# A change to a kernel

A Trainium2 kernel in raw Bass. Each change is traced through the code before it is run; then its result is given, and at the end why.

## The inputs

From the reference program:

~~~python
D_MODEL = 1024
BATCH = 1
SEQ = 512
DEPTH = 1
DEC_BATCH = 8
DEC_SEQ = 4
PAST_LEN = 2048
PAGE_SIZE = 128
HEAD_DIM = 64
RWKV_HEADS = D_MODEL // (2 * HEAD_DIM)
C_A = RWKV_HEADS * HEAD_DIM
R_DECAY = 32
R_ICLR = 32
R_GATE = 96
RW_IN = 3 * C_A + R_DECAY + R_ICLR + R_GATE
NSA_HEADS = D_MODEL // (2 * HEAD_DIM)
NSA_KV_HEADS = 2
NSA_GROUP = NSA_HEADS // NSA_KV_HEADS
C_B = NSA_HEADS * HEAD_DIM
KV_W = 2 * NSA_KV_HEADS * HEAD_DIM
CMP_LEN = 32
CMP_STRIDE = 16
CMP_RATIO = CMP_LEN // CMP_STRIDE
CMP_HIDDEN = HEAD_DIM
SEL_BLOCK = 64
N_SEL = 16
WINDOW = 512
Q_BLOCK = 64
OFF_Q = RW_IN
OFF_KVC = OFF_Q + C_B
OFF_KVS = OFF_KVC + KV_W
OFF_KVW = OFF_KVS + KV_W
OFF_NG = OFF_KVW + KV_W
OFF_MG = OFF_NG + 3 * NSA_HEADS
N_IN = OFF_MG + 2 * D_MODEL
N_GROUPS = 4
EXPERTS_PER_GROUP = 8
N_EXPERTS = N_GROUPS * EXPERTS_PER_GROUP
TOP_K = 2
D_EXPERT = D_MODEL // 2
MOE_BLOCK = 128
RMS_EPS = 1e-6
GN_EPS = 64e-5
NEG_INF = -1e30
FORCE_SCORE = 1e6
F32 = jnp.float32
~~~

The reference program's inputs, by name, type and shape:

~~~text
x_prompt: float32 [1, 512, 1024]
x_sample: float32 [8, 4, 1024]
cache_cmp_kv: float32 [1, 160, 128, 2, 2, 64]
cache_slc_kv: float32 [1, 160, 128, 2, 2, 64]
cache_win_kv: float32 [1, 8, 512, 2, 2, 64]
state_wkv: float32 [1, 8, 8, 64, 64]
state_shift: float32 [1, 8, 1696]
page_table: int32 [8, 16]
norm1: float32 [1, 1024]
w_in: float32 [1, 1024, 5048]
mu_shift: float32 [1, 1696]
w0: float32 [1, 512]
w_decay_up: float32 [1, 32, 512]
a0: float32 [1, 512]
w_iclr_up: float32 [1, 32, 512]
w_gate_up: float32 [1, 96, 512]
k_k: float32 [1, 512]
k_a: float32 [1, 512]
r_k: float32 [1, 8, 64]
ln_x_w: float32 [1, 512]
ln_x_b: float32 [1, 512]
q_norm: float32 [1, 64]
kc_norm: float32 [1, 64]
ks_norm: float32 [1, 64]
kw_norm: float32 [1, 64]
cmp_pe_k: float32 [1, 32, 64]
cmp_w1_k: float32 [1, 32, 64, 64]
cmp_b1_k: float32 [1, 64]
cmp_w2_k: float32 [1, 64, 64]
cmp_pe_v: float32 [1, 32, 64]
cmp_w1_v: float32 [1, 32, 64, 64]
cmp_b1_v: float32 [1, 64]
cmp_w2_v: float32 [1, 64, 64]
w_branch_a: float32 [1, 512, 1024]
w_branch_b: float32 [1, 512, 1024]
w_out: float32 [1, 1024, 1024]
norm2: float32 [1, 1024]
w_route_group: float32 [1, 1024, 4]
b_route_group: float32 [1, 4]
w_route_expert: float32 [1, 1024, 32]
b_route_expert: float32 [1, 32]
w_exp_gate: float32 [1, 32, 1024, 512]
w_exp_up: float32 [1, 32, 1024, 512]
w_exp_down: float32 [1, 32, 512, 1024]
~~~

## The kernel

This version passes the check below. Parts that the changes do not touch are left out, as marked.

~~~python
from contextlib import ExitStack
import concourse.bass as bass
from concourse import mybir
import numpy as np
F32 = mybir.dt.float32
F32R = mybir.dt.float32r
I32 = mybir.dt.int32
U32 = mybir.dt.uint32
ALU = mybir.AluOpType
ACT = mybir.ActivationFunctionType
AX_X = mybir.AxisListType.X
P = 128
D = 1024
KC = D // P
TPR, NB, TS = 512, 8, 4
TSM = NB * TS
T = TPR + TSM
TH = T // 2
HD = 64
RW_IN = 1696
CH = 64
NCH = TPR // CH + 1
TP = NCH * CH
LV = 5
# ... lines 25 to 29 left out
NE, CAP = 32, 64
# ... lines 31 to 36 left out
def shape_constants():
# ... lines 38 to 43 left out
    s, t = p[:, None] % CH, np.arange(CH)[None, :]
    for name, same in (("p", np.ones((P, CH), bool)), ("s", s // TS == t // TS)):
        c["gram_" + name] = np.concatenate([(s < t) & same, (s <= t) & same], 1)
        c["lvl0_" + name] = np.concatenate([(t < s) & (t // 2 == s // 2) & same, (s < t) & (t // 2 == s // 2) & same], 1)
    c["eye2"] = (s == t)
    lv = []
    for l in range(1, LV + 1):
        b = 2 ** l
        lv.append((s // (2 * b) == t // (2 * b)) & (s // b % 2 == 0) & (t // b % 2 == 1))
    c["levels"] = np.concatenate(lv, 1)
    tok = np.arange(T)
    start = np.where(tok < TPR, tok % CH == 0, tok % TS == 0)
    c["restart"] = np.repeat((~start)[None, :], P, 0)
    c["seq"] = ((p % CH)[:, None] // TS == np.arange(NB)[None, :])
# ... lines 58 to 61 left out
    nb = np.arange(TSM)
# ... lines 63 to 70 left out
    c["rowtok"] = np.concatenate([(p[:, None] < TSM) & (p[:, None] // TS == 4 * h + b4[None, :]) & (p[:, None] % TS == st[None, :]) for h in range(2)], 1)
# ... lines 72 to 94 left out
        self.eng, self.sem, self.n = eng, sem, 0
# ... lines 96 to 99 left out
def in_halves(ps):
    return ps.rearrange("p (b n) -> p b n", b=2)[:, :, 0:TH]
def two(ap):
    return ap.rearrange("p (b n) -> p b n", b=2)
def project_inputs(nc, io, PS, sem, cst, z):
    with ExitStack() as ctx:
        def t(name, shape, dt=F32):
            return ctx.enter_context(nc.sbuf_tensor(name, shape, dt))
# ... lines 108 to 122 left out
        for s, (kind, width) in enumerate(slabs):
            if kind == "T" and width == 512:
                units += [(s, "T", 128 * j, 128, 4 * s + j) for j in range(4)]
            elif kind == "T":
                units += [(s, "T", 0, 64, 12), (s, "T", 64, 96, 13)]
            else:
                units += [(s, kind, i, min(P, T - i * P), width) for i in range(5)]
# ... lines 130 to 146 left out
        with nc.Block() as block:
            @block.sync
            def _(sp):
                sp.dma_start(cst[:], io["consts"]).then_inc(cst_in, 16)
                for i in range(2):
                    cs = slice(i * KC // 2, (i + 1) * KC // 2)
# ... lines 153 to 165 left out
            def _(pool):
                nc.gpsimd.memset(z[:, 12:14, :], 0.0).then_inc(zeroed, 1)
                n_st = [0] * NEV
                for k, (s, kind, i, rows, width) in enumerate(tok_units):
                    e = k % NEV
                    pool.wait_ge(normed, k + 1)
                    r = slice(i * P, i * P + rows)
                    if kind == "q":
                        pool.dma_start(io["q_dram"][r, :], ev[0:rows, e, :]).then_inc(stored[e], 16)
                    elif kind == "kvcs":
# ... lines 176 to 181 left out
                    n_st[e] += 16 if kind == "q" else 32
# ... lines 183 to 187 left out
            def _(pe):
                pe.wait_ge(cst_in, 16)
                for c in range(KC):
                    pe.wait_ge(squared, c + 1)
                    o = slice(c * 128, c * 128 + 128)
                    nc.tensor.matmul(PS[:, 3072:3584], cst["ones"], sq[:, c, 0:512], start=(c == 0), stop=(c == KC - 1))
                    last = nc.tensor.matmul(PS[:, 3584:3584 + TSM], cst["ones"], sq[:, c, 512:T],
                                            start=(c == 0), stop=(c == KC - 1))
                last.then_inc(sumsq, 1)
                for i, (s, kind, a, m, b) in enumerate(units):
# ... lines 198 to 200 left out
                    if kind == "T":
# ... lines 202 to 218 left out
            def _(act):
# ... lines 220 to 229 left out
                for i, (s, kind, a, m, b) in enumerate(units):
                    if kind == "T":
                        if i % 2 == 0:
                            act.wait_ge(mm_done, i + 1)
                            nc.scalar.activation(two(z[0:m, b, 0:T]), unit_psum(i), ACT.Copy).then_inc(evac_act, 1)
# ... lines 235 to 239 left out
                    if kind == "kvwg":
                        nc.scalar.activation(gate[0:m, k % NEV, :], unit_psum(i)[:, 256:280], ACT.Sigmoid).then_inc(gated, 1)
                        nc.scalar.activation(ev[0:m, k % NEV, 0:256], unit_psum(i)[:, 0:256], ACT.Copy).then_inc(evac_act, 1)
                    else:
                        nc.scalar.activation(ev[0:m, k % NEV, :], unit_psum(i), ACT.Copy).then_inc(evac_act, 1)
# ... lines 245 to 248 left out
            def _(dve):
                link = Chain(dve, dchain)
                dve.wait_ge(sumsq, 1)
                link(nc.vector.tensor_scalar(rstd[:], PS[:, 3072:3072 + T], 1.0 / D, RMS_EPS, ALU.mult, ALU.add))
# ... lines 253 to 259 left out
                    nc.vector.scalar_tensor_tensor(out=hT[:, c, :], in0=xT[:, c, :], scalar=io["P"]("norm1", c),
                                                   in1=rstd[:], op0=ALU.mult, op1=ALU.mult).then_inc(h_ready, 1)
                dve.wait_ge(zeroed, 1)
                for i, (s, kind, a, m, b) in enumerate(units):
                    if kind == "T" and i % 2 == 1:
                        dve.wait_ge(mm_done, i + 1)
                        nc.vector.tensor_copy(two(z[0:m, b, 0:T]), unit_psum(i)).then_inc(evac_dve, 1)
                for k, (s, kind, i, m, width) in enumerate(tok_units):
                    nh, lo, g = {"q": (8, 0, 0), "kvcs": (2, 256, 1), "kvwg": (2, 0, 2)}[kind]
# ... lines 269 to 273 left out
                    link(nc.vector.tensor_scalar(ssh[0:m, 0:nh], ssh[0:m, 0:nh], 1.0 / HD, RMS_EPS, ALU.mult, ALU.add))
# ... lines 275 to 277 left out
                    link(nc.vector.tensor_tensor(v, v, ssh[0:m, 0:nh].unsqueeze(2).to_broadcast([m, nh, HD]), ALU.mult))
                    nc.vector.tensor_tensor(v, v, gains[0:m, g, :].unsqueeze(1).to_broadcast([m, nh, HD]),
                                            ALU.mult).then_inc(normed, 1)
def rwkv(nc, io, PS, sem, cst, z):
    Pm = io["P"]
    with ExitStack() as ctx:
        def t(name, shape, dt=F32):
            return ctx.enter_context(nc.sbuf_tensor(name, shape, dt))
# ... lines 286 to 291 left out
        AR = t("r_AR", [P, 4, 2, TP])
        BK = t("r_BK", [P, 4, 2, TP])
# ... lines 294 to 298 left out
        wgu = t("r_wgu", [96, 512])
        shift = t("r_shift", [P, 14, NB])
        wc = t("r_wc", [P, 4, NCH - 1 + NB])
# ... lines 302 to 311 stand in the diff
        S = t("r_S", [P, 4, HD])
        Yt = io["Yt"] = t("r_Y", [P, NCH, 4, HD])
        S0 = E3[:, :, 0:512].rearrange("p a (b i) -> p a b i", b=NB)
        SAT = t("r_SAT", [P, 4, 2, CH])
# ... lines 316 to 318 left out
        st1, st2 = t("r_st1", [P, NCH * 4]), t("r_st2", [P, NCH * 4])
        par_in, lora_w, s0_in = sem("r_par_in"), sem("r_lora_w"), sem("r_s0_in")
        mixed, lora_in, lora_mm = sem("r_mixed"), sem("r_lora_in"), sem("r_lora_mm")
        lora_out, kk2_ready, kk_mm, kk_used = sem("r_lora_out"), sem("r_kk2"), sem("r_kkmm"), sem("r_kkused")
# ... lines 323 to 329 stand in the diff
                                                   sem("r_sf_out"))
        gn_ready, back_mm, back_out, oa_ready, out_dma = (sem("r_gn"), sem("r_back_mm"), sem("r_back_out"),
                                                          sem("r_oa"), sem("r_out_dma"))
# ... lines 333 to 336 left out
        tok_mm = sem("r_tok_mm")
# ... lines 338 to 340 left out
        dchain, achain, s_init = sem("r_dchain"), sem("r_achain"), sem("r_s_init")
        def wide(k):
            return PS[:, (k % 4) * 1024:(k % 4) * 1024 + T]
        def mmT(k, m, lhsT, rhs):
            nc.tensor.matmul(wide(k)[0:m, 0:512], lhsT, rhs[:, 0:512], start=True, stop=True)
            return nc.tensor.matmul(wide(k)[0:m, 512:T], lhsT, rhs[:, 512:T], start=True, stop=True)
# ... lines 347 to 362 stand in the diff
                return ap.rearrange("p (n two b) -> p n two b", two=2, b=b)[:, :, odd, :]
            return ap.rearrange("p a (n two b) -> p a n two b", two=2, b=b)[:, :, :, odd, :]
        def packed(ap, l):
            b = 2 ** (l + 1)
            return ap.rearrange("p (n b) -> p n b", b=b) if len(ap.shape) == 2 else ap.rearrange("p a (n b) -> p a n b", b=b)
        def xl(l):
            return slice(l * CH, (l + 1) * CH)
        with nc.Block() as block:
            @block.sync
            def _(sp):
# ... lines 373 to 379 left out
                sp.wait_ge(s_out, NCH - 1)
# ... lines 381 to 397 left out
            def _(pool):
# ... lines 399 to 401 left out
                cs = slice(8, 12)
                shift_rows(G_, link, cs)
                mu = Pm("mu", 8, 4).unsqueeze(2).to_broadcast([P, 4, T])
                link(G_.tensor_tensor(zm[:, cs, 0:T], zm[:, cs, 0:T], mu, ALU.mult))
                link(G_.tensor_tensor(zm[:, cs, 0:T], zm[:, cs, 0:T], z[:, cs, 0:T], ALU.add))
                pool.sem_inc(v_mixed, 1)
                link(G_.memset(zm[:, :, T:TP], 0.0))
                for tile in (BK, AR):
# ... lines 410 to 412 left out
                link(G_.memset(SAT[:], 0.0))
                link(G_.memset(S[:], 0.0))
                pool.sem_inc(s_init, 1)
# ... lines 416 to 418 left out
                for at, end, n in ((0, TPR, CH), (TPR, T, TS)):
# ... lines 420 to 425 left out
            def _(dve):
                link = Chain(dve, dchain)
                V = nc.vector
                def bc(ap, shape):
                    return ap.to_broadcast(shape)
# ... lines 431 to 434 left out
                for cs in (slice(12, 14), slice(4, 8), slice(0, 4)):
                    shift_rows(V, link, cs)
                    for c in range(cs.start, cs.stop):
                        V.scalar_tensor_tensor(out=zm[:, c, 0:T], in0=zm[:, c, 0:T], scalar=Pm("mu", c), in1=z[:, c, 0:T],
                                               op0=ALU.mult, op1=ALU.add).then_inc(mix_done, 1)
# ... lines 440 to 449 left out
                for c in range(4):
                    link(V.tensor_tensor_scan(L[:, c, 0:T], cst["restart"], lw[:, c, 0:T], 0.0, ALU.mult, ALU.add))
# ... lines 452 to 462 left out
                for c in range(4):
                    link(V.tensor_scalar(a_[:, c, 0:T], a_[:, c, 0:T], 1.0, Pm("k_a", c), ALU.subtract, ALU.mult))
                    link(V.scalar_tensor_tensor(out=k_[:, c, 0:T], in0=a_[:, c, 0:T], scalar=1.0, in1=k_[:, c, 0:T],
                                                op0=ALU.add, op1=ALU.mult))
                dve.wait_ge(exps, 1)
                link(V.scalar_tensor_tensor(out=AR[:, :, 0, 0:T], in0=kk[:, :, 0:T], scalar=-1.0, in1=KD[:, :, 0:T],
                                            op0=ALU.mult, op1=ALU.mult))
                dve.wait_ge(exps, 2)
                link(V.tensor_tensor(AR[:, :, 1, 0:T], r_[:, :, 0:T], BD[:, :, 0:T], ALU.mult))
                dve.wait_ge(exps, 3)
                link(V.tensor_tensor(BK[:, :, 0, 0:T], kka[:, :, 0:T], E3[:, :, 0:T], ALU.mult))
                link(V.tensor_tensor(BK[:, :, 1, 0:T], k_[:, :, 0:T], E3[:, :, 0:T], ALU.mult))
# ... lines 475 to 482 left out
                for c in range(4):
                    dve.wait_ge(bonus_mm, c + 1)
                    link(V.tensor_tensor(a_[:, c, 0:T], wide(c), v_[:, c, 0:T], ALU.mult))
# ... lines 486 to 517 stand in the diff
                    link(V.reduce_sum(m, Yt[:, c], AX_X))
                    link(V.tensor_scalar(m, m, 1.0 / HD, None, ALU.mult))
# ... lines 520 to 540 stand in the diff
                    e = expd[pr % 2]
                    if pr >= 2:
                        dve.wait_ge(sf_mm, pr - 1)
                    V.tensor_tensor(e[:, 0], bc(U[:, pr, :].unsqueeze(1), [P, NB, HD]), seq, ALU.mult)
                    link(V.tensor_tensor(e[:, 1], bc(tok[(NCH - 1) % 2][:, 0, pr, :].unsqueeze(1), [P, NB, HD]), seq, ALU.mult))
                    dve.sem_inc(exp_out, 1)
                spread(0)
                link(V.tensor_tensor(S0, S0, bc(wc[:, :, 8:16].unsqueeze(3), [P, 4, NB, HD]), ALU.mult))
                for pr in range(4):
# ... lines 550 to 552 left out
                    V.tensor_tensor(S0[:, pr], S0[:, pr], PS[:, 512 * (pr % 2):512 * (pr % 2) + 512].rearrange(
                        "p (b i) -> p b i", b=NB), ALU.add).then_inc(sf_out, 1)
                center(NCH - 1)
                Yf = Yt[:].rearrange("p c a i -> p (c a) i")
                link(V.tensor_scalar(st2[:], st2[:], 1.0 / HD, GN_EPS, ALU.mult, ALU.add))
# ... lines 558 to 560 left out
                link(V.tensor_tensor(Yf, Yf, bc(st2[:].unsqueeze(2), [P, NCH * 4, HD]), ALU.mult))
                dve.sem_inc(gn_ready, 1)
                for pr in range(4):
                    dve.wait_ge(back_mm, pr + 1)
                    link(V.tensor_scalar(BD[:, pr, 0:T], PS[:, pr * 1024:pr * 1024 + T], Pm("ln_w", pr), Pm("ln_b", pr),
                                         ALU.mult, ALU.add))
                    link(V.tensor_tensor(BD[:, pr, 0:T], BD[:, pr, 0:T], a_[:, pr, 0:T], ALU.add))
                    V.tensor_tensor(BD[:, pr, 0:T], BD[:, pr, 0:T], g_[:, pr, 0:T], ALU.mult).then_inc(oa_ready, 1)
            @block.scalar
            def _(act):
# ... lines 571 to 578 left out
                for c in range(4):
# ... lines 580 to 584 left out
                    A(g_[:, c, 0:T], wide(3 * c + 2), ACT.Copy).then_inc(lora_out, 1)
# ... lines 586 to 593 left out
                A(lw[:, :, 0:T], lw[:, :, 0:T], ACT.Exp).then_inc(exps, 1)
                A(wc[:, :, 0:8], L[:, :, CH - 1:TPR:CH], ACT.Exp)
                A(wc[:, :, 8:16], L[:, :, TPR + TS - 1:T:TS], ACT.Exp).then_inc(exps, 1)
# ... lines 597 to 627 stand in the diff
            def _(pe):
                M = nc.tensor.matmul
                pe.wait_ge(lora_w, 32)
                pe.wait_ge(lora_in, 1)
                for c in range(4):
                    cs = slice(c * P, (c + 1) * P)
# ... lines 634 to 648 left out
                pe.wait_ge(s_init, 1)
                def grams(c):
                    ts = slice(c * CH, (c + 1) * CH)
                    if c == NCH - 1:
                        pe.wait_ge(s0_in, 16)
                        pe.wait_ge(g1_out, c)
                        for pr in range(4):
                            for b in range(NB):
                                for h in halves:
                                    s4 = slice(TPR + TS * b, TPR + TS * b + TS)
                                    last = M(psSAT[h, pr, :, TS * b:TS * b + TS], S0[h, pr, b, :], AR[h, pr, :, s4],
                                             start=True, stop=True)
                        last.then_inc(sat_mm, 1)
                        pe.wait_ge(sat_out, 1)
# ... lines 663 to 671 stand in the diff
                    if c:
                        pe.wait_ge(tok_out, c)
                    if k3 == 2 and c >= 1:
                        pe.wait_ge(s_out, c)
                    for pr in range(4):
                        for h in halves:
                            last = M(psTok[h, k3, pr], (v_, BD, KD)[k3][h, pr, c * CH:(c + 1) * CH],
# ... lines 679 to 705 stand in the diff
                        pe.wait_ge(s_out, min(c, NCH - 1))
                    for pr in range(4):
                        for h in halves:
                            if c < NCH - 1:
# ... lines 710 to 726 stand in the diff
                    for pr in range(4):
                        for h in halves:
                            if c < NCH - 1:
# ... lines 730 to 736 stand in the diff
                    tk = tok[c % 2]
# ... lines 738 to 768 stand in the diff
                    if pr >= 2:
                        pe.wait_ge(sf_out, pr - 1)
                    for h in halves:
                        o = 512 * (pr % 2)
                        M(PS[h, o:o + 512], tk[h, 1, pr], expd[pr % 2][h, 0], start=True, stop=False)
                        last = M(PS[h, o:o + 512], tk[h, 2, pr], expd[pr % 2][h, 1], start=False, stop=True)
# ... lines 775 to 777 left out
                for pr in range(4):
                    for c in range(NCH):
                        for h in halves:
                            o = pr * 1024 + c * CH
                            last = M(PS[h, o:o + CH], Yt[h, c, pr], cst["eye2"][h, :], start=True, stop=True)
# ... lines 783 to 791 left out
def compress(nc, io, PS, sem, cst, table, kcT_p, vc_p, kcT_s, vc_s):
    with ExitStack() as ctx:
        def t(name, shape, dt=F32):
            return ctx.enter_context(nc.sbuf_tensor(name, shape, dt))
# ... lines 796 to 815 left out
        half = (slice(0, HD), slice(HD, P))
# ... lines 817 to 821 left out
        with nc.Block() as block:
# ... lines 823 to 837 left out
            def _(pe):
                M = nc.tensor.matmul
# ... lines 840 to 899 left out
            def _(act):
# ... lines 901 to 907 left out
                for kv in range(2):
                    for a in range(2):
                        src = PS[:, 512 * kv + 16 * a:512 * kv + 16 * (a + NKC_P)].rearrange("p (n l) -> p l n", l=16)
                        last = A(cols[:, kv, 16 * a:16 * a + 16, 0:NKC_P], src, ACT.Copy)
# ... lines 912 to 931 left out
            def _(dve):
# ... lines 933 to 937 left out
                for kv, name in enumerate(("b1k", "b1v")):
                    link(V.tensor_tensor(bias[half[kv], 0:1], hidden_ps(0, 0)[half[kv], NKC_P:NKC_P + 1], io["P"](name)[half[kv]],
                                         ALU.add))
                dve.sem_inc(bias_out, 1)
                for r, (n, nb) in enumerate(ins):
# ... lines 943 to 946 left out
                    ps = PS[0:nk, 3072:3072 + nb * 256].rearrange("p (b k n) -> p b k n", b=nb, k=2)
                    link(V.tensor_copy(kraw[0:nk, 0:nb], ps))
# ... lines 949 to 955 left out
                    link(V.tensor_scalar(s, s, 1.0 / HD, RMS_EPS, ALU.mult, ALU.add))
# ... lines 957 to 959 left out
                    link(V.tensor_tensor(k, k, s3.unsqueeze(3).to_broadcast([nk, nb, 2, HD]), ALU.mult))
                    gb = gain[0:nk].unsqueeze(1).unsqueeze(1).to_broadcast([nk, nb, 2, HD])
# ... lines 962 to 977 left out
def prompt_attention(nc, io, PS, sem, cst, kcT_p, vc_p, table, kv, wkv):
    with ExitStack() as ctx:
        def t(name, shape, dt=F32):
            return ctx.enter_context(nc.sbuf_tensor(name, shape, dt))
# ... lines 982 to 995 left out
        half = (slice(0, HD), slice(HD, P))
# ... lines 997 to 1007 left out
        def psS(k):
# ... lines 1009 to 1016 left out
        with nc.Block() as block:
# ... lines 1018 to 1045 left out
            def _(pe):
                M, X = nc.tensor.matmul, nc.tensor.transpose
                pe.wait_ge(q_in, 128)
                for m in range(4):
                    for i in range(4):
                        last = X(PS[:, 512 * m + i * P:512 * m + i * P + P], qrow[:, i, m].rearrange("p g d -> p (g d)"),
# ... lines 1052 to 1054 left out
                for br in range(2):
                    for i in range(4):
                        last = X(PS[:, 2048 + 512 * br + i * P:2048 + 512 * br + i * P + P], krow[:, br, i], cst["ident"])
# ... lines 1058 to 1120 left out
            def _(dve):
# ... lines 1122 to 1151 left out
                def mask(k):
# ... lines 1153 to 1157 left out
                    V.reduce_max(mx[:, k % 3, :], psS(k)[:, :, 0:n], AX_X, negate=True).then_inc(masked, 1)
# ... lines 1159 to 1194 left out
            def _(act):
                A = nc.scalar.activation
                for m in (0, 2):
                    act.wait_ge(tr_mm, m + 1)
                    A(qT[:, m, :], PS[:, 512 * m:512 * m + 512], ACT.Copy, scale=0.125).then_inc(tr_out, 1)
                act.wait_ge(tr_mm, 5)
                A(kT[:, 0, :], PS[:, 2048:2560], ACT.Copy).then_inc(tr_out, 1)
# ... lines 1202 to 1221 left out
                def compressed_turned(i):
                    act.wait_ge(cT_mm, i + 1)
                    A(pcT[0:NKC_P, i].rearrange("p g m q -> p (g m q)"), PS[0:NKC_P, 3072:4096], ACT.Copy).then_inc(cT_out, 1)
                def output(i):
                    act.wait_ge(o_mm, i + 1)
                    A(obT[:, :, i * P:i * P + P], psO(i).rearrange("p (m q) -> p m q", m=4), ACT.Copy).then_inc(o_out, 1)
# ... lines 1228 to 1237 left out
def sample_attention(nc, io, PS, sem, cst, kcT_s, vc_s, table, kv_first, wkv):
    with ExitStack() as ctx:
        def t(name, shape, dt=F32):
            return ctx.enter_context(nc.sbuf_tensor(name, shape, dt))
# ... lines 1242 to 1271 left out
        with nc.Block() as block:
# ... lines 1273 to 1291 left out
            def _(pe):
                M, X = nc.tensor.matmul, nc.tensor.transpose
# ... lines 1294 to 1301 left out
                for hf in range(2):
# ... lines 1303 to 1329 left out
                    X(PS[0:NKC_S, MISC:MISC + P], Ec[:, 0:NKC_S], cst["ident"]).then_inc(pc_mm, 1)
# ... lines 1331 to 1366 left out
                    X(PS[0:HD, MISC + 256:MISC + 384], o64[:], cst["ident"]).then_inc(back_mm, 1)
# ... lines 1368 to 1459 left out
def merge_and_route(nc, io, PS, sem, cst, wk, x1, first, second):
    with ExitStack() as ctx:
        def t(name, shape, dt=F32, c=ctx):
            return c.enter_context(nc.sbuf_tensor(name, shape, dt))
# ... lines 1464 to 1502 left out
        with nc.Block() as block:
# ... lines 1504 to 1552 left out
            def _(pe):
                M = nc.tensor.matmul
# ... lines 1555 to 1614 left out
            def _(act):
# ... lines 1616 to 1623 left out
                for i in range(6):
# ... lines 1625 to 1633 left out
                    if i:
                        j = i - 1
                        act.wait_ge(h2T_mm, j + 1)
                        A(h2T[:, :, j * P:j * P + rows[j]],
                          PS[:, 2048:3072].rearrange("p (c t) -> p c t", c=KC)[:, :, 0:rows[j]], ACT.Copy).then_inc(h2T_out, 1)
# ... lines 1639 to 1642 left out
            def _(dve):
# ... lines 1644 to 1648 left out
                for u in range(2 * KC):
                    j, n = u // 2, u % 2
                    dve.wait_ge(sig_out, u + 1)
                    ps = PS[:, 2048 * n + 1024:2048 * n + 2048].rearrange("p (k t) -> p k t", k=2)[:, :, 0:TH]
                    link(V.tensor_tensor(sg[:, n], sg[:, n], ps, ALU.mult))
                    V.tensor_tensor(mT[:, j, n * TH:n * TH + TH], sg[:, n, 0], sg[:, n, 1], ALU.add).then_inc(merged, 1)
                dve.wait_ge(small_in, 16 * 8)
                for i in range(5):
                    for hf in range(2):
# ... lines 1658 to 1660 left out
                        V.tensor_tensor(xs, xs, PS[0:rows[i], 512 * (n % 4):512 * (n % 4) + 512], ALU.add).then_inc(x1_ready, 1)
# ... lines 1662 to 1704 left out
                steps = -(-T // CAP) - 1
# ... lines 1706 to 1738 left out
def experts(nc, io, PS, sem, cst, first, second):
    with ExitStack() as ctx:
        def t(name, shape, dt=F32):
            return ctx.enter_context(nc.sbuf_tensor(name, shape, dt))
# ... lines 1743 to 1758 left out
        x_mm, x_out, gu_mm, silu_out = sem("e_x_mm"), sem("e_x_out"), sem("e_gu_mm"), sem("e_silu_out")
# ... lines 1760 to 1762 left out
        psX = PS[:, 0:512].rearrange("p (c t) -> p c t", c=KC)
        psG, psU = PS[top, 512:1024], PS[low, 1024:1536]
# ... lines 1765 to 1775 left out
        with nc.Block() as block:
# ... lines 1777 to 1793 left out
            def _(pool):
# ... lines 1795 to 1806 left out
                for n in range(2):
                    pool.wait_ge(x_mm, n + 1)
                    gather(n, toks[:, n + NX:n + NX + 1])
                for n in range(NE):
                    ahead = n + 2 + NX
                    if ahead < NE:
                        pool.wait_ge(x_mm, n + 3)
# ... lines 1814 to 1831 left out
            def _(pe):
                M, X = nc.tensor.matmul, nc.tensor.transpose
                def rows_in(n, i, arrivals):
                    pe.wait_ge(x_in[i], arrivals)
                    pe.wait_ge(x_out, n)
# ... lines 1837 to 1839 left out
                    last.then_inc(x_mm, 1)
                def gate_up(n, b, s, arrivals):
                    pe.wait_ge(x_out, n + 1)
# ... lines 1843 to 1887 left out
            def _(act):
                A = nc.scalar.activation
                def rows_out(n, b):
                    act.wait_ge(x_mm, n + 1)
                    A(xs[:, b], psX, ACT.Copy).then_inc(x_out, 1)
                def silu(n, b):
                    act.wait_ge(gu_mm, 2 * n + 2)
                    A(g[:, b, :], psG, ACT.Silu).then_inc(silu_out, 1)
                def y_high(n, b):
                    act.wait_ge(y_mm, 2 * n + 2)
                    A(ye[:, b, DE:D], psY[1], ACT.Copy).then_inc(y_out, 1)
# ... lines 1899 to 1918 left out
            def _(dve):
                V = nc.vector
                def product(n, b):
                    dve.wait_ge(silu_out, n + 1)
                    V.tensor_tensor(g[:, b, :], g[:, b, :], psU, ALU.mult).then_inc(h_out, 1)
# ... lines 1924 to 1946 left out
def combine(nc, io, PS, sem, wk, x1):
    with ExitStack() as ctx:
# ... lines 1949 to 1951 left out
        with nc.Block() as block:
# ... lines 1953 to 1962 left out
            def _(dve):
                for i in range(5):
                    r = rows[i]
                    dve.wait_ge(y_in[i], 16)
                    for k in range(2):
                        nc.vector.scalar_tensor_tensor(out=x1[0:r, i, :], in0=y2[0:r, i, k, :], scalar=wk[0:r, i, k:k + 1],
                                                       in1=x1[0:r, i, :], op0=ALU.mult, op1=ALU.add).then_inc(done, 1)
# ... lines 1970 to 1974 left out
            def sem(name):
                own.append(nc.alloc_semaphore(name))
                return own[-1]
# ... lines 1978 to 1980 left out
        PS = ctx.enter_context(nc.psum_tensor("PS", [P, 4096], F32))
        cst_t = ctx.enter_context(nc.sbuf_tensor("cst", [P, CONSTS.shape[1]], F32))
# ... lines 1983 to 1989 left out
        cst = Consts()
# ... lines 1991 to 2112 left out
~~~

## The check

Each version is built for the chip and then run in the instruction-level simulator with its race detector on. The run must end, and the outputs must be finite and agree with the reference within bounds. A version can fail by a data race, a semaphore race, a deadlock, NaN or inf, wrong values, a read of memory that it has not written, or a refusal by the build. The simulator fills memory that was never written with NaN and refuses most reads of bytes that still belong to an earlier tile.

## Change 1, to the kernel above

~~~diff
--- before.py
+++ after.py
@@ -302,10 +302,13 @@
         spare = z[:, 0:4, :].rearrange("p a s -> p (a s)")
         tok = [t("r_tok", [P, 3, 4, CH])[:],
                spare[:, 0:768].rearrange("p (k a s) -> p k a s", k=3, a=4)]
-        G = [t("r_G", [P, 2, 4, 2, CH])[:], spare[:, 768:1792].rearrange("p (k a b s) -> p k a b s", k=2, a=4, b=2)]
-        TB = [t("r_TB", [P, 4, 2, CH])[:],
-              spare[:, 1792:2304].rearrange("p (a b s) -> p a b s", a=4, b=2)]
-        NT = t("r_NT", [P, 4, LV, CH])
+        spare2 = z[:, 8:14, :].rearrange("p a s -> p (a s)")
+        G = [t("r_G", [P, 2, 4, 2, CH])[:]] + [ap.rearrange("p (k a b s) -> p k a b s", k=2, a=4, b=2)
+                                               for ap in (spare[:, 768:1792], spare2[:, 0:1024])]
+        TB = [t("r_TB", [P, 4, 2, CH])[:]] + [ap.rearrange("p (a b s) -> p a b s", a=4, b=2)
+                                              for ap in (spare[:, 1792:2304], spare2[:, 1024:1536])]
+        NT = [t("r_NT", [P, 4, LV, CH])[:],
+              spare2[:, 1536:1536 + 4 * LV * CH].rearrange("p (a l s) -> p a l s", a=4, l=LV)]
         X = sp2
         U0 = t("r_U0", [P, 4, CH])
         U = t("r_U", [P, 4, CH])
@@ -323,7 +326,9 @@
         L_ready, exps, ops_ready, e3_free = sem("r_L"), sem("r_exps"), sem("r_ops"), sem("r_e3free")
         bonus_in, bonus_mm, bonus_out = sem("r_bonus_in"), sem("r_bonus_mm"), sem("r_bonus_out")
         gram, gram_out, tok_out = sem("r_gram"), sem("r_gram_out"), sem("r_tok_out")
-        x_mm, x_out, t_mm, t_out = sem("r_x_mm"), sem("r_x_out"), sem("r_t_mm"), sem("r_t_out")
+        x_mm, x_out = (sem("r_xa_mm"), sem("r_xb_mm")), (sem("r_xa_out"), sem("r_xb_out"))
+        t_mm, t_out = (sem("r_ta_mm"), sem("r_tb_mm")), (sem("r_ta_out"), sem("r_tb_out"))
+        nt_out = sem("r_nt_out")
         u0_mm, u0_out, u_mm, u_out = sem("r_u0_mm"), sem("r_u0_out"), sem("r_u_mm"), sem("r_u_out")
         y_mm, y_out, s_mm, s_out = sem("r_y_mm"), sem("r_y_out"), sem("r_s_mm"), sem("r_s_out")
         sat_mm, sat_out, exp_out, sf_mm, sf_out = (sem("r_sat_mm"), sem("r_sat_out"), sem("r_exp_out"), sem("r_sf_mm"),
@@ -347,16 +352,23 @@
         halves = (slice(0, 64), slice(64, 128))
         psG = PS[:, 0:1024].rearrange("p (k a b s) -> p k a b s", k=2, a=4, b=2)
         psN = PS[:, 1024:1280].rearrange("p (a s) -> p a s", a=4)
-        psX = PS[:, 1280:1408].rearrange("p (a s) -> p a s", a=4)
-        psTok = PS[:, 1536:2304].rearrange("p (k a s) -> p k a s", k=3, a=4)
-        psS = PS[:, 2304:2560].rearrange("p (a s) -> p a s", a=4)
-        psT = PS[:, 2560:2816].rearrange("p (a b s) -> p a b s", a=4, b=2)
+        psT = [PS[:, o:o + 256].rearrange("p (a b s) -> p a b s", a=4, b=2) for o in (1024, 1536)]
+        psX = [PS[:, o:o + 128].rearrange("p (a s) -> p a s", a=4) for o in (1280, 1792)]
+        psTok = PS[:, 2048:2816].rearrange("p (k a s) -> p k a s", k=3, a=4)
+        psS = PS[:, 2816:3072].rearrange("p (a s) -> p a s", a=4)
         psU0 = PS[:, 3072:3328].rearrange("p (a s) -> p a s", a=4)
         psU = PS[:, 3328:3584].rearrange("p (a s) -> p a s", a=4)
         psY = PS[:, 3584:3840].rearrange("p (a s) -> p a s", a=4)
         psSAT = PS[:, 0:512].rearrange("p (a b s) -> p a b s", a=4, b=2)
         def levels(c):
             return LV if c < NCH - 1 else 1
+        EARLY = 2
+        def late(l):
+            return int(l >= EARLY)
+        def steps(c, l):
+            return (LV - EARLY) * c + l - EARLY + 1 if late(l) else EARLY * c + l + 1
+        def last_step(c):
+            return levels(c) - 1
         def parity(ap, l, odd):
             b = 2 ** (l + 1)
             if len(ap.shape) == 2:
@@ -486,32 +498,35 @@
                 dve.sem_inc(bonus_out, 1)
                 link(V.memset(X[:, :, 0:LV * CH], 0.0))
                 dve.sem_inc(x_zeroed, 1)
-                def masks(c):
+                def inverse_masks(c):
                     kind = "s" if c == NCH - 1 else "p"
-                    g, tb = G[c % 2], TB[c % 2]
+                    g, tb, nt = G[c % 3], TB[c % 3], NT[c % 2]
                     dve.wait_ge(gram, c + 1)
                     mG = bc(cst["gram_" + kind].rearrange("p (b s) -> p b s", b=2).unsqueeze(1), [P, 4, 2, CH])
                     m0 = cst["lvl0_" + kind].rearrange("p (b s) -> p b s", b=2)
                     link(V.tensor_tensor(g[:, 0], psG[:, 0], mG, ALU.mult))
-                    mL = cst["levels"].rearrange("p (l s) -> p l s", l=LV)
-                    n = levels(c)
-                    V.tensor_tensor(NT[:, :, 0:n], bc(g[:, 0, :, 0, :].unsqueeze(2), [P, 4, n, CH]),
-                                    bc(mL[:, 0:n].unsqueeze(1), [P, 4, n, CH]), ALU.mult)
+                    V.tensor_tensor(nt[:, :, 0], g[:, 0, :, 0, :], bc(cst["levels"][:, 0:CH].unsqueeze(1), [P, 4, CH]), ALU.mult)
                     V.tensor_tensor(tb[:, :, 0, :], psN, bc(m0[:, 0:1, :], [P, 4, CH]), ALU.mult)
                     link(V.tensor_tensor(tb[:, :, 1, :], g[:, 0, :, 0, :], bc(m0[:, 1:2, :], [P, 4, CH]), ALU.mult))
                     tb8 = tb.rearrange("p a b s -> p (a b) s")
-                    link(V.tensor_tensor(tb8, tb8, bc(cst["eye2"].unsqueeze(1), [P, 8, CH]), ALU.add))
-                    dve.sem_inc(gram_out, 1)
+                    V.tensor_tensor(tb8, tb8, bc(cst["eye2"].unsqueeze(1), [P, 8, CH]), ALU.add).then_inc(gram_out, 1)
+                def value_masks(c):
+                    kind = "s" if c == NCH - 1 else "p"
+                    g, n = G[c % 3], levels(c)
+                    mG = bc(cst["gram_" + kind].rearrange("p (b s) -> p b s", b=2).unsqueeze(1), [P, 4, 2, CH])
                     V.tensor_tensor(g[:, 1], psG[:, 1], mG, ALU.mult).then_inc(g1_out, 1)
+                    if n > 1:
+                        mL = cst["levels"].rearrange("p (l s) -> p l s", l=LV)
+                        V.tensor_tensor(NT[c % 2][:, :, 1:n], bc(g[:, 0, :, 0, :].unsqueeze(2), [P, 4, n - 1, CH]),
+                                        bc(mL[:, 1:n].unsqueeze(1), [P, 4, n - 1, CH]), ALU.mult).then_inc(nt_out, 1)
                 def level(c, l):
-                    tb = TB[c % 2]
-                    dve.wait_ge(t_mm, c * LV + l + 1)
+                    tb, ps = TB[c % 3], psT[late(l)]
+                    dve.wait_ge(t_mm[late(l)], steps(c, l))
                     if l < LV - 1:
                         o = parity(tb[:, :, 0], l, 0)
-                        V.tensor_tensor(o, o, packed(psT[:, :, 0], l), ALU.add)
+                        V.tensor_tensor(o, o, packed(ps[:, :, 0], l), ALU.add)
                     o = parity(tb[:, :, 1], l, 1)
-                    V.tensor_tensor(o, o, packed(psT[:, :, 1], l), ALU.add).then_inc(t_out, 1)
-                    dve.wait_ge(t_out, c * LV + l + 1)
+                    V.tensor_tensor(o, o, packed(ps[:, :, 1], l), ALU.add).then_inc(t_out[late(l)], 1)
                 def center(c):
                     dve.wait_ge(y_out, c + 1)
                     m = st1[:, 4 * c:4 * c + 4]
@@ -520,21 +535,32 @@
                     link(V.tensor_tensor(Yt[:, c], Yt[:, c], bc(m.unsqueeze(2), [P, 4, HD]), ALU.subtract))
                     link(V.tensor_tensor(ysq[:], Yt[:, c], Yt[:, c], ALU.mult))
                     link(V.reduce_sum(st2[:, 4 * c:4 * c + 4], ysq[:], AX_X))
-                for c in range(-1, NCH - 1):
-                    masks(c + 1)
+                for c in range(-2, NCH - 1):
+                    early, middle = c + 2, c + 1
+                    if early < NCH:
+                        inverse_masks(early)
+                    if 0 <= middle < NCH - 1:
+                        level(middle, 2)
+                    if early < NCH:
+                        value_masks(early)
                     if c >= 0:
                         dve.wait_ge(y_mm, c + 1)
                         link(V.tensor_tensor(S[:], S[:], bc(wc[:, :, c:c + 1], [P, 4, HD]), ALU.mult))
-                    level(c + 1, 0)
+                    if early < NCH:
+                        level(early, 0)
                     if c >= 0:
                         dve.wait_ge(s_mm, c + 1)
                         V.tensor_tensor(S[:], S[:], psS, ALU.add).then_inc(s_out, 1)
+                    if 0 <= middle < NCH - 1:
+                        level(middle, 3)
+                    if c >= 0:
+                        center(c)
+                    if early < NCH - 1:
+                        level(early, 1)
+                    if 0 <= middle < NCH - 1:
+                        level(middle, 4)
+                    if c >= 0:
                         dve.wait_ge(s_out, c + 1)
-                    for l in range(1, levels(c + 1)):
-                        level(c + 1, l)
-                        if l == 1 and c >= 0:
-                            center(c)
-                center(NCH - 2)
                 dve.wait_ge(u_out, NCH)
                 seq = bc(cst["seq"].unsqueeze(2), [P, NB, HD])
                 def spread(pr):
@@ -597,31 +623,37 @@
                 act.wait_ge(ops_ready, 1)
                 act.wait_ge(x_zeroed, 1)
                 def level(c, l):
-                    act.wait_ge(x_mm, c * LV + l + 1)
-                    A(parity(X[:, :, xl(l)], l, 0), packed(psX, l), ACT.Copy).then_inc(x_out, 1)
-                for c in range(-1, NCH):
-                    if c < NCH - 1:
-                        if c + 1 == NCH - 1:
-                            act.wait_ge(s_init, 1)
-                            act.wait_ge(sat_mm, 1)
-                            A(SAT[:, :, :, 0:TSM], psSAT[:, :, :, 0:TSM], ACT.Copy).then_inc(sat_out, 1)
+                    k = late(l)
+                    act.wait_ge(x_mm[k], steps(c, l))
+                    A(parity(X[:, :, xl(l)], l, 0), packed(psX[k], l), ACT.Copy).then_inc(x_out[k], 1)
+                for c in range(-2, NCH):
+                    early, middle = c + 2, c + 1
+                    if early == NCH - 1:
+                        act.wait_ge(s_init, 1)
+                        act.wait_ge(sat_mm, 1)
+                        A(SAT[:, :, :, 0:TSM], psSAT[:, :, :, 0:TSM], ACT.Copy).then_inc(sat_out, 1)
                     if c >= 0:
                         act.wait_ge(u0_mm, c + 1)
                         A(U0[:], psU0, ACT.Copy).then_inc(u0_out, 1)
+                    if 0 <= middle < NCH - 1:
+                        level(middle, 2)
+                    if c >= 0:
                         act.wait_ge(u_mm, c + 1)
-                        if c:
-                            act.wait_ge(s_mm, c)
                         A(U[:], psU, ACT.Copy).then_inc(u_out, 1)
-                    if c < NCH - 1:
-                        level(c + 1, 0)
+                    if early < NCH:
+                        level(early, 0)
                     if c >= 0:
                         act.wait_ge(y_mm, c + 1)
                         A(Yt[:, c], psY, ACT.Copy).then_inc(y_out, 1)
-                    if c < NCH - 1:
-                        for l in range(1, levels(c + 1)):
-                            level(c + 1, l)
-                        act.wait_ge(tok_mm, 3 * (c + 2))
-                        A(tok[(c + 1) % 2], psTok, ACT.Copy).then_inc(tok_out, 1)
+                    if 0 <= middle < NCH - 1:
+                        level(middle, 3)
+                    if early < NCH - 1:
+                        level(early, 1)
+                    if 0 <= middle < NCH - 1:
+                        level(middle, 4)
+                    if 0 <= middle < NCH:
+                        act.wait_ge(tok_mm, 3 * (middle + 1))
+                        A(tok[middle % 2], psTok, ACT.Copy).then_inc(tok_out, 1)
                 act.wait_ge(root_in, 5)
                 A(st2[:], st2[:], ACT.Sqrt).then_inc(root_out, 1)
             @block.tensor
@@ -663,9 +695,13 @@
                     if c:
                         pe.wait_ge(g1_out, c)
                     for pr in range(4):
+                        for k2 in range(2):
+                            for h in halves:
+                                M(psG[h, k2, pr], BK[h, pr, k2, ts], AR[h, pr, :, ts], start=True, stop=True)
+                    if c:
+                        pe.wait_ge(t_out[0], steps(c - 1, 1))
+                    for pr in range(4):
                         for h in halves:
-                            for k2 in range(2):
-                                M(psG[h, k2, pr], BK[h, pr, k2, ts], AR[h, pr, :, ts], start=True, stop=True)
                             last = M(psN[h, pr], AR[h, pr, 0, ts], BK[h, pr, 0, ts], start=True, stop=True)
                     last.then_inc(gram, 1)
                 def token_major(c, k3):
@@ -679,27 +715,30 @@
                                      cst["eye2"][h, :], start=True, stop=True)
                     last.then_inc(tok_mm, 1)
                 def level_x(c, l):
-                    pe.wait_ge(gram_out, c + 1)
-                    if l:
-                        pe.wait_ge(t_out, c * LV + l)
+                    if l == 0:
+                        pe.wait_ge(gram_out, c + 1)
+                    else:
+                        pe.wait_ge(t_out[late(l - 1)], steps(c, l - 1))
+                        pe.wait_ge(nt_out, c + 1)
                     for pr in range(4):
                         for h in halves:
-                            last = M(packed(psX[h, pr], l), NT[h, pr, l], parity(TB[c % 2][h, pr, 0], l, 0),
+                            last = M(packed(psX[late(l)][h, pr], l), NT[c % 2][h, pr, l], parity(TB[c % 3][h, pr, 0], l, 0),
                                      start=True, stop=True)
-                    last.then_inc(x_mm, 1)
+                    last.then_inc(x_mm[late(l)], 1)
                 def level_t(c, l):
-                    pe.wait_ge(x_out, c * LV + l + 1)
+                    pe.wait_ge(x_out[late(l)], steps(c, l))
+                    ps = psT[late(l)]
                     for pr in range(4):
+                        if l < LV - 1:
+                            for h in halves:
+                                M(packed(ps[h, pr, 0], l), TB[c % 3][h, pr, 1], parity(X[h, pr, xl(l)], l, 0),
+                                  start=True, stop=True)
                         for h in halves:
-                            if l < LV - 1:
-                                M(packed(psT[h, pr, 0], l), TB[c % 2][h, pr, 1], parity(X[h, pr, xl(l)], l, 0),
-                                  start=True, stop=True)
-                            last = M(packed(psT[h, pr, 1], l), X[h, pr, xl(l)], parity(TB[c % 2][h, pr, 1], l, 1),
+                            last = M(packed(ps[h, pr, 1], l), X[h, pr, xl(l)], parity(TB[c % 3][h, pr, 1], l, 1),
                                      start=True, stop=True)
-                    last.then_inc(t_mm, 1)
-                def solve(c):
-                    g, tk, ts = G[c % 2], tok[c % 2], slice(c * CH, (c + 1) * CH)
-                    pe.wait_ge(t_out, c * LV + levels(c))
+                    last.then_inc(t_mm[late(l)], 1)
+                def solve_right(c):
+                    g, tk, ts = G[c % 3], tok[c % 2], slice(c * CH, (c + 1) * CH)
                     pe.wait_ge(tok_out, c + 1)
                     pe.wait_ge(g1_out, c + 1)
                     if c:
@@ -710,17 +749,19 @@
                                 M(psU0[h, pr], AR[h, pr, 0, ts], S[h, pr], start=True, stop=False)
                             else:
                                 M(psU0[h, pr], SAT[h, pr, 0], cst["eye2"][h, :], start=True, stop=False)
+                        for h in halves:
                             last = M(psU0[h, pr], g[h, 1, pr, 0], tk[h, 0, pr], start=False, stop=True)
                     last.then_inc(u0_mm, 1)
-                    if c < NCH - 1:
-                        token_major(c + 1, 0)
+                def solve(c):
+                    l = last_step(c)
+                    pe.wait_ge(t_out[late(l)], steps(c, l))
                     pe.wait_ge(u0_out, c + 1)
                     for pr in range(4):
                         for h in halves:
-                            last = M(psU[h, pr], TB[c % 2][h, pr, 1], U0[h, pr], start=True, stop=True)
+                            last = M(psU[h, pr], TB[c % 3][h, pr, 1], U0[h, pr], start=True, stop=True)
                     last.then_inc(u_mm, 1)
                 def outputs(c):
-                    g, tk, ts = G[c % 2], tok[c % 2], slice(c * CH, (c + 1) * CH)
+                    g, tk, ts = G[c % 3], tok[c % 2], slice(c * CH, (c + 1) * CH)
                     pe.wait_ge(u_out, c + 1)
                     if c:
                         pe.wait_ge(y_out, c)
@@ -730,7 +771,9 @@
                                 M(psY[h, pr], AR[h, pr, 1, ts], S[h, pr], start=True, stop=False)
                             else:
                                 M(psY[h, pr], SAT[h, pr, 1], cst["eye2"][h, :], start=True, stop=False)
+                        for h in halves:
                             M(psY[h, pr], g[h, 1, pr, 1], tk[h, 0, pr], start=False, stop=False)
+                        for h in halves:
                             last = M(psY[h, pr], g[h, 0, pr, 1], U[h, pr], start=False, stop=True)
                     last.then_inc(y_mm, 1)
                 def state(c):
@@ -738,31 +781,48 @@
                     for pr in range(4):
                         for h in halves:
                             M(psS[h, pr], tk[h, 1, pr], U[h, pr], start=True, stop=False)
+                        for h in halves:
                             last = M(psS[h, pr], tk[h, 2, pr], tk[h, 0, pr], start=False, stop=True)
                     last.then_inc(s_mm, 1)
-                for c in range(-1, NCH):
-                    if c < NCH - 1:
-                        grams(c + 1)
+                for c in range(-2, NCH):
+                    early, middle = c + 2, c + 1
+                    inverse = 0 <= middle < NCH - 1
+                    if early < NCH:
+                        grams(early)
+                    if c >= 0:
+                        solve_right(c)
+                    if inverse:
+                        level_x(middle, 2)
+                    if 0 <= middle < NCH:
+                        token_major(middle, 0)
                     if c >= 0:
                         solve(c)
-                    if c < NCH - 1:
-                        level_x(c + 1, 0)
+                    if inverse:
+                        level_t(middle, 2)
+                    if early < NCH:
+                        level_x(early, 0)
                     if c >= 0:
                         outputs(c)
-                    if c < NCH - 1:
-                        level_t(c + 1, 0)
-                        if c >= 0:
-                            state(c)
-                        n = levels(c + 1)
-                        for l in range(1, n):
-                            level_x(c + 1, l)
-                            level_t(c + 1, l)
-                            if l < 3:
-                                token_major(c + 1, l)
-                            elif l == 3 and c < 0:
-                                token_major(c + 1, 0)
-                        for k3 in range(n, 3):
-                            token_major(c + 1, k3)
+                    if inverse:
+                        level_x(middle, 3)
+                    if early < NCH:
+                        level_t(early, 0)
+                    if 0 <= c < NCH - 1:
+                        state(c)
+                    if inverse:
+                        level_t(middle, 3)
+                    if early < NCH - 1:
+                        level_x(early, 1)
+                    if 0 <= middle < NCH:
+                        token_major(middle, 1)
+                    if inverse:
+                        level_x(middle, 4)
+                    if early < NCH - 1:
+                        level_t(early, 1)
+                    if 0 <= middle < NCH:
+                        token_major(middle, 2)
+                    if inverse:
+                        level_t(middle, 4)
                 tk = tok[(NCH - 1) % 2]
                 for pr in range(4):
                     pe.wait_ge(exp_out, pr + 1)
~~~

### Trace

1. Hunks, in order.
 - Buffers: `spare2 = z[:, 8:14]`; G and TB gain a third slot, NT a second.
 - Semaphores: x and t split into pairs; `nt_out` is new.
 - PSUM (512 fp32 per bank): psG banks 0-1; psN, psT[0], psX[0] bank 2; psT[1], psX[1] bank 3; psTok banks 4-5; psS bank 5; psU0 and psU bank 6; psY bank 7. Helpers `late`, `steps`, `last_step`.
 - DVE: `masks` split in two; the `t_out` self-wait is dropped; loop from -2.
 - ACT: new order; the `s_mm` wait before U is dropped.
 - PE: psN split off behind `t_out[0]`; `solve_right` split from `solve`; h loops regrouped; loop from -2.

2. Space and shapes. TP = 9*64 = 576. spare holds 4*576 = 2304 columns, all used. spare2 holds 3456 if z rows are TP wide, as the old slice ending at 2304 suggests; it uses 1024+512+1280 = 2816. No SBUF growth. The splits (4*2*64, 4*5*64) are consistent.

3. Are z rows 8:14 still wanted when G[2], TB[2] and NT[1] are written? Pool's printed reads of z 8:12 are linked and precede `pool.sem_inc(s_init, 1)`; PE waits `s_init` before `grams`; DVE waits `gram`. DVE's own mix reads come earlier on its queue, and linked DVE instructions follow them before the first `gram` wait. The lines that define `sp2` and some other views are left out, so an alias there cannot be settled.

4. Slot reuse. In trip c, `inverse_masks(c+2)` writes TB and G slot (c+2)%3, chunk c-1's, last read by `solve(c-1)` and `outputs(c-1)`. Both precede `grams(c+2)` on PE, whose MATMULs complete in order, and DVE waits `gram`. NT[c%2] was last read by `level_x(c,4)` in trip c-1, also before. X has one slice per level, and ACT rewrites a slice only after a later `x_mm`. These reuses are ordered.

5. Counts. `steps(0,0)=1`, `steps(0,1)=2`, `steps(1,0)=3`; late: `steps(0,2)=1`, `steps(0,4)=3`, `steps(1,2)=4`. Chunk 8 has level 0 only: `steps(8,0)=17`, after 16 early increments, and `last_step(8)=0`. `nt_out` reaches 8; only chunks 0..7 wait on it, up to 8. Each matches its increments.

6. Deadlock, first trips.
 - Trip -2: grams(0), x(0,0), t(0,0), x(0,1), t(0,1), with DVE and ACT in the same order.
 - Trip -1: PE emits x as (0,2),(1,0),(0,3),(1,1),(0,4); ACT consumes that order. The t order agrees with DVE, with `value_masks(1)` between.
 - Trip 0: u0, x(1,2), u, x(2,0), y, x(1,3), x(2,1), x(1,4); ACT has the same sequence. DVE does S*=, level(2,0), S+=, level(1,3), center, level(2,1), level(1,4), each wait supplied by an earlier PE item.

7. Deadlock, last trips. In c=6, `grams(8)` waits `g1_out` 8 and `t_out[0]` 16, both from trip 5; it posts `sat_mm`, and ACT's first item answers it. In c=7, `token_major(8,2)` waits `s_out` 8, given by that trip's S add. In c=8, `solve(8)` waits `t_out[0]` 17. Nothing cycles.

8. Removed waits. Dropping ACT's `s_mm` wait: U is overwritten after `u_mm`, issued after `state(c-1)` on PE, so its reads have ended. Dropping DVE's `t_out` self-wait: the next level of a chunk needs a `t_mm` whose PE chain waited on `t_out`. The final `gram_out` mask add is likewise behind `level_x(c,0)`.

9. Accumulation groups. The Trainium skill's PSUM page says that a `first_mm` clears bits over bank and written quadrants. The regrouped loops start h=0 and h=1 in different quadrants and finish each pr before the next starts. No open group is cleared.

10. Bank conflicts, every bank but 3 (bank 4, psTok alone, has the `tok_out` wait). The same page says that TensorE writing while VectorE reads one bank and quadrant collides even on different bytes.
 - Banks 0-1: `g1_out`, and `sat_out` for psSAT.
 - Bank 2: psN waits `t_out[0]` at steps(c-1,1); psX[0] waits `gram_out` or `t_out[0]`; psT[0] waits `x_out[0]`.
 - Bank 5: `token_major(.,2)` waits `s_out`; `state(c)` follows the `tok_out` wait.
 - Bank 6: `u0_out`, `u_out`. Bank 7: `y_out`. All close.

11. Bank 3: what holds `level_x(c+1,2)` back from DVE's `level(c,4)`? At the end of PE trip c-1, `level_t(c,4)` writes psT[1]; DVE then reads `packed(ps[:, :, 1], l)` there and increments `t_out[1]`. In PE trip c:
 - `grams(c+2)` waits `g1_out` c+2 and `t_out[0]` at steps(c+1,1). DVE posts both in trip c-1 before `level(c,4)`.
 - `solve_right(c)` waits `tok_out` c+1 (ACT, which in this loop waits on no DVE semaphore), `g1_out` c+1, and `s_out` c, posted before `level(middle,4)`.
 - `level_x(c+1,2)` waits `t_out[late(1)]`, which is `t_out[0]`, and `nt_out` c+2: both earlier again.
 With c=0: needed values are `t_out[0]` 4 and `nt_out` 2, while level(0,4) posts `t_out[1]` 3. The first wait for that 3 is in `solve(0)`, after `level_x(1,2)`.

12. Consequence. PE writes psX[1] (columns 1792-1919) while nothing orders DVE's read of psT[1] (1536-1791): one bank, same quadrants. Could the bytes overlap? No; the next psT[1] write comes after `solve(c)`, so byte order holds and only the bank rule is broken. The grams and right-side matmuls give DVE time on a usual schedule, so a detector judging actual overlap could let it go.

13. Weighing. Counts, slots, deadlock and byte order close. An open pair stands in bank 3, unordered in every trip c from 0 to 6, first at `level_x(1,2)` against `level(0,4)`. The forecast is a race by bank conflict, with real doubt because a long stretch of PE work separates the two accesses in time.

Verdict before the run: it fails with a data race (chance of passing: 46 in 100).

### Result

The version failed with a data race.

~~~text
PsumBankConflict: PSUM bank conflict (core 0): PE WRITE(PS) and the earlier DVE READ(PS) both use PSUM bank 3, partitions 0-31, and nothing orders them: the earlier instruction is DVE instruction #214 and engine PE is only synchronized with DVE instructions through #213.
Prior Instruction I-1225 : DVE TensorTensor wait:S[r_tb_mm]>=3 out=[dt.float32@r_TB_set+96:[[512, 128], [128, 4], [1, 32]]] in=[dt.float32@r_TB_set+96:[[512, 128], [128, 4], [1, 32]], dt.float32@PS_set+1568:[[4096, 128], [64, 4], [1, 32]]] op=AluOpType.add  update:S[r_tb_out]++1
Current Instruction I-2173 :  PE Matmult wait:S[r_nt_out]>=2 out=[dt.float32@PS_set+1792:[[4096, 64], [1, 32]]] in=[dt.float32@z_set+1792:[[8064, 64], [16, 4], [1, 8]], dt.float32@z_set+6272:[[8064, 64], [1, 64]]] start_tensor_calc=True stop_tensor_calc=True tile_size=(64, 64) tile_position=(0, 0) 
~~~

## Trying a fix

Step 11 found this: DVE #214, waiting `r_tb_mm` >= 3, is `level(0, 4)` reading bank 3; PE's write at column 1792, waiting `r_nt_out` >= 2, is `level_x(1, 2)`. A repair must make each such write wait for the previous chunk's last `t_out[1]`.

~~~diff
--- before.py
+++ after.py
@@ -721,4 +721,6 @@
                         pe.wait_ge(t_out[late(l - 1)], steps(c, l - 1))
                         pe.wait_ge(nt_out, c + 1)
+                    if l == EARLY and c:
+                        pe.wait_ge(t_out[late(l)], steps(c - 1, last_step(c - 1)))
                     for pr in range(4):
                         for h in halves:
~~~

The new wait asks for `t_out[1]` >= 3c, from 3 at chunk 1 to 21 at chunk 7. DVE posts it after `level_t(c - 1, 4)`, which PE issued one trip earlier, so no cycle arises. It also keeps ACT's read of `psX[1]` behind that DVE read. Other banks recount as closed; the remaining doubt is a second conflict the first one hid, perhaps through a left-out alias of the new `z` slots. Chance of passing: 84 in 100.

The patched version passed the check.

The run confirms that the wait closes the bank 3 race, and the check finds no second fault behind it; the patched version was not run on a chip. The patch cures the fault. It gives up any overlap of `level_x(c + 1, 2)` with DVE's `level(c, 4)`. The try's "must make each such write wait" is too strong: views that share no bank would also keep the pair apart.

## Why change 1 failed

The Trainium skill's PSUM page gives the rule: two engines in one bank and quadrant collide even at disjoint columns. Before the change, psX stood in bank 2 and psT in bank 5, and `solve(c)` waited for chunk c's last `t_out` before `level_x(c + 1, 0)`, so the pair was kept apart both by bank and by order. On a chip, overlap in time would raise `PSUM_COLLISION` and the read would mostly return wrong data; whether the two overlap there is not run.

The trace in hindsight. The forecast was right, and steps 11 and 12 decided it. Step 6 lists trip 0 of DVE from "S*=" and leaves out `inverse_masks(2)`, `level(1,2)` and `value_masks(2)`, which come first and bring no deadlock; its "each wait supplied by an earlier PE item" is loose, since `center(0)` waits `y_out`, which ACT posts after `y_mm`. Step 2's condition on z is settled: the row stride 8064 is 14 * 576. The doubt in steps 12 and 13, that a detector might judge by actual overlap, is settled: it asks for ordering. Step 3's possible alias rests on left-out lines; the patched version passes, but no printed line closes it.

To carry over. When a change moves PSUM views so that accesses of two different engines come to share a bank and quadrant, check for waits that order each such pair, also across chunks, even where their columns are disjoint; a semaphore split in two may post the awaited half before the other half's last read.
